# A change to a kernel

A Trainium2 kernel in Tile for eight cores. Each change is traced through the code before it is run; then its result is given, and at the end why.

## The inputs

From the reference program:

~~~python
D_MODEL = 1024
BATCH = 1
SEQ = 512
DEPTH = 2
GRID_W = 64
CTX_LEN = 256
EPS = 1e-6
N_HEADS = 8
N_KV_HEADS = 2
GQA_GROUP = N_HEADS // N_KV_HEADS
HEAD_DIM = 64
AXIS_DIM = HEAD_DIM // 2
ATT_W = N_HEADS * HEAD_DIM
KV_W = N_KV_HEADS * HEAD_DIM
ATT_SCALE = HEAD_DIM ** -0.5
ROPE_THETA = 10000.0
Q_BLOCK = 128
SC_W = 512
CONV_K = 3
HY_W = 512
HY_ORDER = 2
HY_BANDS = 16
HY_EMB = 1 + 2 * HY_BANDS
HY_FH = 64
HY_FAST_DECAY = 0.3
HY_SLOW_DECAY = 1.5
HY_DECAY_TARGET = 1e-2
PEER_HEADS = 8
PEER_NKEYS = 128
PEER_N = PEER_NKEYS * PEER_NKEYS
PEER_DK = 128
PEER_TOPK = 16
PEER_CHUNK = 128
Q0 = 0
K0 = Q0 + ATT_W
V0 = K0 + KV_W
SC0 = V0 + KV_W
HY0 = SC0 + 3 * SC_W
GT0 = HY0 + (HY_ORDER + 1) * HY_W
IN_W = GT0 + 3 * D_MODEL
kernel_name = 'hybrid_attn_conv_hyena_peer_dit'
~~~

The reference program's inputs, by name, type and shape, before any split over the cores:

~~~text
x: bfloat16 [1, 512, 1024]
c: bfloat16 [1, 1024]
ctx: bfloat16 [1, 256, 1024]
c_ctx: bfloat16 [1024]
w_mod: bfloat16 [2, 1024, 6144]
b_mod: bfloat16 [2, 6144]
g_norm1: bfloat16 [2, 1024]
g_norm2: bfloat16 [2, 1024]
w_in: bfloat16 [2, 1024, 6912]
q_gain: bfloat16 [2, 64]
k_gain: bfloat16 [2, 64]
sc_conv_w: bfloat16 [2, 3, 512]
hy_conv_w: bfloat16 [2, 3, 1536]
hy_conv_b: bfloat16 [2, 1536]
hy_w1: bfloat16 [2, 33, 64]
hy_b1: bfloat16 [2, 64]
hy_f1: bfloat16 [2, 64]
hy_w2: bfloat16 [2, 64, 64]
hy_b2: bfloat16 [2, 64]
hy_f2: bfloat16 [2, 64]
hy_w3: bfloat16 [2, 64, 2048]
hy_decay: bfloat16 [2, 2, 512]
hy_bias: bfloat16 [2, 2, 512]
w_br_att: bfloat16 [2, 512, 1024]
w_br_sc: bfloat16 [2, 512, 1024]
w_br_hy: bfloat16 [2, 512, 1024]
w_out: bfloat16 [2, 1024, 1024]
peer_wq: bfloat16 [2, 1024, 1024]
peer_subkeys: bfloat16 [2, 8, 2, 128, 64]
peer_u: bfloat16 [2, 16384, 1024]
peer_v: bfloat16 [2, 16384, 1024]
g_final: bfloat16 [1024]
~~~

## The kernel

This version passes the check below. Parts that the changes do not touch are left out, as marked.

~~~python
import math
import numpy as np
import concourse.bass as bass
from concourse import mybir
F32 = mybir.dt.float32
F16 = mybir.dt.float16
BF16 = mybir.dt.bfloat16
I32 = mybir.dt.int32
AF = mybir.ActivationFunctionType
OP = mybir.AluOpType
AX = mybir.AxisListType
RG = [list(range(8))]
# ... lines 13 to 39 left out
def _rope():
    inv = 10000.0 ** (-np.arange(0, 32, 2, dtype=np.float64) / 32)
    pos = np.arange(512)
    out = np.zeros((512, 2, 64))
    for half, p in enumerate((pos // 64, pos % 64)):
        ang = p[:, None] * inv[None, :]
        for k in range(2):
            s = slice(half * 32 + k * 16, half * 32 + k * 16 + 16)
            out[:, 0, s] = np.cos(ang)
            out[:, 1, s] = np.sin(ang) * (-1 if k == 0 else 1)
    full = np.zeros((8, 96, 2, 64))
    full[:, 0:64] = out.reshape(8, 64, 2, 64)
    full[:, 64:96, 0] = 1.0
    return np.ascontiguousarray(full.reshape(768, 128)).astype(np.float32)
def kernel(tc, ins, outs):
    nc = tc.nc
    out_ap = outs[0]
    pid = nc.sync.partition_id()
    V, S, G, T = nc.vector, nc.scalar, nc.gpsimd, nc.tensor
    def exch(dst, src, **kw):
        with tc.collective(replica_groups=RG, shared_outs=[dst], sems=1) as cc:
            (sem,) = cc.sems
            inc = cc.remote_dma_broadcast_einops(dst, src, remote_sem=sem, **kw)
            cc.wait_inc(sem, inc, acquire=[dst])
    class Coll:
# ... lines 65 to 68 left out
        def send(self, dst, src, **kw):
            sem = self.sems.pop(0)
            inc = self.cc.remote_dma_broadcast_einops(dst, src, remote_sem=sem, **kw)
            self.cc.wait_inc(sem, inc, acquire=[dst])
        def close(self):
            assert not self.sems
            self.cm.__exit__(None, None, None)
    from contextlib import ExitStack
    es = ExitStack()
    perm = es.enter_context(tc.tile_pool(name="perm", bufs=1))
    psum = es.enter_context(tc.tile_pool(name="psum", bufs=1, space=bass.MemoryType.PSUM))
    def ps(shape, dt=F32, bufs=8):
        return psum.tile(shape, dt, tag="ps", bufs=bufs, name="ps", padded_shape=None)
    def rsqrt_ip(pool, x, shape, tag):
        y = pool.tile(shape, F32, name=tag + "y", tag=tag + "y")
        t = pool.tile(shape, F32, name=tag + "t", tag=tag + "t")
        y, t = y[:], t[:]
        V.tensor_scalar(out=y.bitcast(I32), in0=x.bitcast(I32), scalar1=-0.5, scalar2=float(0x5F3759DF),
                        op0=OP.mult, op1=OP.add)
        for it in range(2):
# ... lines 89 to 97 stand in the diff
                    pattern=[[-1, 128]], channel_multiplier=1)
    identb = perm.tile([128, 128], BF16, name="identb")
    V.tensor_copy(identb[:], ident[:])
    identh = perm.tile([128, 128], F16, name="identh")
    V.tensor_copy(identh[:], ident[:])
    onesh = perm.tile([128, 128], F16, name="onesh")
    V.memset(onesh[:], 1.0)
    onesb = perm.tile([128, 128], BF16, name="onesb")
    V.memset(onesb[:], 1.0)
    rows = perm.tile([52, 128], BF16, name="rows")
    S.dma_start(rows[40:52, :], ins["b_mod"].rearrange("l (k p) -> (l k) p", p=128))
    S.dma_start(rows[0:16, :], ins["g_norm1"].rearrange("l (k p) -> (l k) p", p=128))
    S.dma_start(rows[16:32, :], ins["g_norm2"].rearrange("l (k p) -> (l k) p", p=128))
    S.dma_start(rows[32:40, :], ins["g_final"].rearrange("(k p) -> k p", p=128))
    iota128 = perm.tile([96, 128], I32, name="iota128")
    iotaX = perm.tile([128, 128, 8], F16, name="iotaX")
    vecs = perm.tile([128, 60], F32, name="vecs")
# ... lines 115 to 135 left out
    def load_wbr(l):
        t = perm.tile([128, 3, 4, 1024], BF16, tag="wbr", name="wbr")
        for i, br in enumerate(("w_br_att", "w_br_sc", "w_br_hy")):
            nc.sync.dma_start(t[:, i], ins[br][l].rearrange("(p q) d -> p q d", q=4))
        return t
    def load_rows(name, l, tag, dst=None):
        if dst is None:
            dst = perm.tile([128, 8, 1024], BF16, tag=tag, name=tag + "r")
        for i in range(2):
            nc.sync.dma_start(dst[:, 4 * i:4 * i + 4, :],
                              ins[name][l, 512 * i:512 * i + 512, :].rearrange("(k p) d -> p k d", p=128))
        return dst
    modT = [perm.tile([128, 48, 2], F32, name=f"modT{l}") for l in range(2)]
    boot = perm.tile([128, 16384], BF16, tag="uT", name="boot")
# ... lines 150 to 162 stand in the diff
    decb = fp0.tile([128, 2, 2, 64], BF16, name="decb")
# ... lines 164 to 170 stand in the diff
    for i in range(2):
        nc.sync.dma_start(wm0[:, 4 * i:4 * i + 4],
                          ins["w_mod"][0, 512 * i:512 * i + 512].rearrange("(k p) n -> p k n", p=128))
    xo = perm.tile([128, 1024], BF16, name="xo", tag="ust", bufs=3)
# ... lines 175 to 186 stand in the diff
    T.transpose(cp[:], sil[:], ident[0:16, 0:16])
    cpv = cp[:].rearrange("p (c k) -> p k c", c=2)
    V.tensor_copy(cT[:, :, 0:2], cpv)
    V.tensor_tensor(out=cT[:, :, 2:4], in0=cpv, in1=cT[:, :, 0:2], op=OP.subtract)
    def modulation(l, wm):
        mown = perm.tile([128, 6, 2], F32, name=f"mown{l}")
        mall = perm.tile([128, 8, 12], F32, name=f"mall{l}")
        mps = ps([128, 6, 4])
        for j in range(6):
            for k in range(8):
                T.matmul(mps[:, j, :], lhsT=wm[:, k, j * 128:(j + 1) * 128], rhs=cT[:, k, :],
                         start=(k == 0), stop=(k == 7))
        V.tensor_tensor(out=mown[:], in0=mps[:, :, 0:2],
                        in1=vecs[:, 40 + 6 * l:46 + 6 * l].unsqueeze(2).to_broadcast([128, 6, 2]), op=OP.add)
        V.tensor_tensor(out=mown[:], in0=mown[:], in1=mps[:, :, 2:4], op=OP.add)
        exch(mall[:], mown[:].rearrange("p j c -> p (j c)"), repeat="R p f -> S p R f")
        return mall
    def modulation_end(l, mall):
        m = modT[l]
        V.tensor_copy(m[:].rearrange("p (r j) c -> p r (j c)", r=8), mall[:])
        for base, row in ((8, 8 * l), (32, 16 + 8 * l)):
            sl = m[:, base:base + 8, :]
            V.tensor_scalar(out=sl, in0=sl, scalar1=1.0, scalar2=None, op0=OP.add)
            V.tensor_tensor(out=sl, in0=sl, in1=vecs[:, row:row + 8].unsqueeze(2).to_broadcast([128, 8, 2]),
# ... lines 211 to 219 stand in the diff
            t = pool.tile([128, 8, 96], F32, name=name, tag=name)
        V.tensor_copy(t[:, :, 0:64], modT[l][:, base:base + 8, 0:1].to_broadcast([128, 8, 64]))
# ... lines 222 to 287 stand in the diff
        filt[(l, L)] = K
        rn = rns[(l, L)].unsqueeze(1).to_broadcast([128, 2, 128])
        bias = hbias[:, l].rearrange("p o c -> p (o c)").unsqueeze(1).to_broadcast([128, 2, 128])
        for f2 in range(nt // 2):
            pk = ps([128, 2, 2, 128])
            for fi in range(2):
                f = f2 * 2 + fi
                for ri in range(2):
                    for t in range(nt):
                        T.matmul(pk[:, fi, ri], lhsT=fw[:, t, ri, f * 128:(f + 1) * 128], rhs=abs_[(l, L)][:, ri, t],
                                 start=(t == 0), stop=(t == nt - 1))
            Kf = K[:, 2 * f2:2 * f2 + 2].rearrange("p f i o c -> p f i (o c)")
            for i in range(2):
                V.tensor_tensor(out=Kf[:, :, i], in0=pk[:, :, i], in1=rn, op=OP.mult)
            V.tensor_tensor(out=Kf[:, :, 0], in0=Kf[:, :, 0], in1=bias, op=OP.add)
            S.activation(Kf[:, :, 2], Kf[:, :, 1], AF.Copy, scale=-1.0)
            yield
        filt_done[l].add(L)
    xT = perm.tile([128, 8, 96], F32, name="xT")
    def rstd_of(pool, src, n, mid=None):
        sq = pool.tile([128, 8, 96], BF16, name="sq", tag="sq")
# ... lines 309 to 315 left out
        V.tensor_scalar(out=r[:, 0:n], in0=pr[:, 0:n], scalar1=1.0 / 1024, scalar2=EPS, op0=OP.mult, op1=OP.add)
        rsqrt_ip(pool, r[:, 0:n], [128, n], "rq")
        return r
    def load_cw(l):
        cwr = perm.tile([8, 128], BF16, name="cwr", tag="cwr")
        V.memset(cwr[:], 0.0)
        hw, hb, sw = ins["hy_conv_w"], ins["hy_conv_b"], ins["sc_conv_w"]
        nc.sync.dma_start(cwr[0:3, 0:64], hw[l, :, bass.ds(pid * 64, 64)])
        nc.sync.dma_start(cwr[0:3, 64:128], hw[l, :, bass.ds(512 + pid * 64, 64)])
        nc.sync.dma_start(cwr[3:4, 0:64], hb[l:l + 1, bass.ds(pid * 64, 64)])
        nc.sync.dma_start(cwr[3:4, 64:128], hb[l:l + 1, bass.ds(512 + pid * 64, 64)])
        nc.sync.dma_start(cwr[4:7, 0:64], sw[l])
        nc.sync.dma_start(cwr[4:7, 64:128], hw[l, :, bass.ds(1024 + pid * 64, 64)])
        nc.sync.dma_start(cwr[7:8, 64:128], hb[l:l + 1, bass.ds(1024 + pid * 64, 64)])
        return cwr
    def own_qkv(l, pool, coll, dsts, hi, lo, mid=None):
        gain = pool.tile([96, 2, 64], BF16, name="gain")
        G.dma_start(gain[:, 0, :], ins["q_gain"][l].partition_broadcast(96))
# ... lines 334 to 341 stand in the diff
        gsw = gain[:].rearrange("p q (h k c) -> p q h k c", h=2, k=2)
        rsn = rope[:, 1].rearrange("p (h k c) -> p h k c", h=2, k=2)
        for q in range(2):
            for k in range(2):
                V.tensor_tensor(out=sg[:, q, :, k], in0=gsw[:, q, :, 1 - k], in1=rsn[:, :, k], op=OP.mult)
        w = wqkv_t[l]
        pq, pk = ps([96, 512]), ps([96, 256])
        for src, n2 in ((hi, 768), (lo, 640)):
            if src is None:
                continue
            last = src is lo or lo is None
            for dc in range(8):
                T.matmul(pq[:], lhsT=src[:, dc, :], rhs=w[:, dc, 0:512], start=(dc == 0 and src is hi),
# ... lines 355 to 361 stand in the diff
        V.reduce_sum(out=rs[:], in_=sq[:].rearrange("p (h c) -> p h c", c=64), axis=AX.X)
        V.tensor_scalar(out=rs[:], in0=rs[:], scalar1=1.0 / 64, scalar2=EPS, op0=OP.mult, op1=OP.add)
        rsqrt_ip(pool, rs[:], [96, 10], "rqo")
        xn = (pool.tile([96, 640], F32, name="xn")[:] if l else boot[0:96, 10752:12032].bitcast(F32)).rearrange(
            "p (h c) -> p h c", c=64)
        V.tensor_tensor(out=xn[:, 0:8], in0=pq[:].rearrange("p (h c) -> p h c", c=64),
# ... lines 368 to 380 stand in the diff
            m = b - a
            V.tensor_tensor(out=xr[:, a:b], in0=xn[:, a:b], in1=cg[:, q:q + 1].to_broadcast([96, m, 64]), op=OP.mult)
            for k in range(2):
                V.tensor_tensor(out=xwv[:, a:b, :, k], in0=xnv[:, a:b, :, 1 - k],
                                in1=sg[:, q, :, k].unsqueeze(1).to_broadcast([96, m, 2, 16]), op=OP.mult)
        V.tensor_tensor(out=xr, in0=xr, in1=xw[:], op=OP.add)
        if mid is not None:
# ... lines 388 to 396 stand in the diff
            pt = ps([64, 4, 96])
            for i in range(4):
                T.transpose(pt[:, i], xr[:, 4 * g + i], ident[0:96, 0:96])
            for dst, a, b in ((sL, 0, 64), (sC, 64, 96)):
                if dst is None:
                    continue
                S.activation(dst[0:64, 4 * g:4 * g + 4], pt[:, :, a:b], AF.Copy)
                if split:
                    V.tensor_tensor(out=dst[64:128, 4 * g:4 * g + 4], in0=pt[:, :, a:b],
                                    in1=dst[0:64, 4 * g:4 * g + 4], op=OP.subtract)
        pt = ps([64, 2, 96])
        for g in range(2):
            T.transpose(pt[:, g], xr[:, 8 + g], ident[0:96, 0:96])
# ... lines 410 to 415 left out
        qTL, qTC, kk, vv = dsts
# ... lines 417 to 419 left out
        coll.send(vv, vs[:], rearrange="R (q a) S f -> S (R a) q f", sizes={"a": 16})
        if split:
            coll.send(qTC, sC[:], **a2a)
    def open_start(l, apo):
        hall = perm.tile([128, 8, 8, 96], F16, tag="hall", name="hall")
        if l == 0:
            qTL = apo.tile([128, 8, 64], F16, name="qTL", tag="qTL")[:]
            qTC = apo.tile([128, 8, 32], F16, name="qTC", tag="qTC")[:]
            kk = apo.tile([128, 8, 192], F16, name="kk", tag="kk")[:]
            vv = apo.tile([128, 6, 64], F16, name="vv", tag="vv")[:]
            return hall, (qTL, qTC, kk, vv), Coll([hall[:], qTL, qTC, kk, vv])
        d = perm.tile([128, 3072], F16, tag="K0_512", name="dst1")
        qTL = d[0:64, 0:512].rearrange("p (r t) -> p r t", r=8)
# ... lines 433 to 439 stand in the diff
        ysend = apo.tile([64, 8, 3, nown], F16, name="ysend", tag="ysend")
        gsend = apo.tile([128, 8, 3, nown], F16, name="gsend", tag="gsend")
        qTL, qTC, kk, vv = qkv
        split = l == 0
        ko = kk.rearrange("p R (h q a) -> p h q R a", h=2 if split else 1, a=16)
        def attn():
            yield from attend([0, 1, 2, 3], [(0, 4), (4, 6)], [0, 1, 2, 3, 4, 5], ysend[:, :, 0, 0:64])
            if l == 0:
                yield from attend([4, 5], [(4, 6)], [4, 5], ysend[:, :, 0, 64:96])
        def attend(qtiles, kranges, ktiles, outs_):
            nk = sum(b - a for a, b in kranges) * 128
            nq = len(qtiles) * 128
            pT = ap.tile([128, 6, 512], F16, name="pT", tag="pT", bufs=1)
# ... lines 453 to 466 left out
            nxt = scores(qtiles[0])
            yield
            for qi, qt in enumerate(qtiles):
# ... lines 470 to 481 left out
                if qi + 1 < len(qtiles):
                    nxt = scores(qtiles[qi + 1])
# ... lines 484 to 502 left out
        def conv3(dst, src, w):
            S.activation(dst, src, AF.Identity, scale=cw[:, w + 1:w + 2], bias=cw[:, w + 3:w + 4])
            n = dst.shape[1]
            V.scalar_tensor_tensor(out=dst[:, 1:n], in0=src[:, 0:n - 1], scalar=cw[:, w:w + 1], in1=dst[:, 1:n],
                                   op0=OP.mult, op1=OP.add)
            V.scalar_tensor_tensor(out=dst[:, 0:n - 1], in0=src[:, 1:n], scalar=cw[:, w + 2:w + 3],
                                   in1=dst[:, 0:n - 1], op0=OP.mult, op1=OP.add)
        def convs(nm, N, t0, t1):
            nt = N // 128
            fw, iv = dft[N]
            def tl(shape, dt, name, bufs=1):
                return ap.tile(shape, dt, name=name + nm, tag=name + nm, bufs=bufs)
            def proj(c0):
                pp = ps([128, 512])
                for dc in range(8):
# ... lines 518 to 523 stand in the diff
            yield
            p3 = proj(256)
            cg = tl([64, N], F32, "cg")
            S.activation(cg[:], p3[0:64, 0:N], AF.Copy)
            bg = tl([64, N], F32, "bg")
            S.activation(bg[:], p3[64:128, 0:N], AF.Copy)
            yield
            p2 = proj(128)
            s2 = tl([128, N], F32, "s2")
            V.tensor_tensor(out=s2[0:64, :], in0=p2[0:64, 0:N], in1=cg[:], op=OP.mult)
            S.activation(s2[64:128, :], p2[64:128, 0:N], AF.Copy)
            c2 = tl([128, N], F32, "c2")
            conv3(c2[:], s2[:], 4)
# ... lines 537 to 545 stand in the diff
                hall2 = perm.tile([128, 8, 8, nown], F16, tag="hall", name="hall2")
                coll = Coll([gr[:], yr[:], hall2[:]])
                mstate.update(coll=coll, hall=hall2)
                coll.send(gr[:].rearrange("p r b t -> p r (b t)"), gsend[:].rearrange("p s b t -> p s (b t)"),
                          rearrange="R p S f -> S p R f")
            while N not in filt_done[l]:
                yield
            K = filt[(l, N)]
            ptv = ps([128, nt, 128])
            for t in range(nt):
                T.transpose(ptv[:, t], c1[:, t * 128:(t + 1) * 128], ident[:])
            nz = 2 if l == 0 else 1
            zin = tl([128, nt, 2, 64], F16, "zin", 2)
# ... lines 559 to 564 left out
            for o in range(2):
# ... lines 566 to 584 left out
                if o == 0:
# ... lines 586 to 596 left out
                    if nz == 2:
                        V.tensor_tensor(out=zin[:, :, 1], in0=z1[:], in1=zin[:, :, 0], op=OP.subtract)
                    yield
                else:
                    py = ps([128, 512])
                    for f in range(nt):
                        for ri in range(2):
                            T.matmul(py[:, 0:N], lhsT=Y[:, f, ri, :], rhs=iv[:, f, ri, :],
                                     start=(f == 0 and ri == 0), stop=(f == nt - 1 and ri == 1))
                    V.scalar_tensor_tensor(out=ysend[:, :, 2, t0:t1],
                                           in0=py[64:128, 0:N].rearrange("p (s t) -> p s t", s=8), scalar=1.0 / N,
                                           in1=c2[64:128, :].rearrange("p (s t) -> p s t", s=8),
                                           op0=OP.mult, op1=OP.mult)
        gr = apo.tile([128, 8, 3, nown], F16, name="gr", tag="gr")
# ... lines 611 to 619 stand in the diff
                            rearrange="R (a q) S f -> S (R a) q f", sizes={"a": 16})
        wo = load_rows("w_out", l, "w_in")
        gt1 = expand(ap, l, GT1, n, "gt1x")
        sub = perm.tile([128, 1024], BF16, tag="ust", bufs=3, name="sub")
        subv = sub[:].rearrange("p (h q d) -> p h q d", h=8, q=2)
        nc.sync.dma_start(subv, ins["peer_subkeys"][l].rearrange("h p n d -> n h p d"))
        ufill = load_u(l)
        take(ufill, 3)
        wbr = wbr_t[l]
        acc = ap.tile([128, 8, n], F32, name="macc", tag="macc")
        mm = ap.tile([128, 8, n], F16, name="mm", tag="mm")
        for br in range(3):
            pms = [ps([128, 4, n]) for _ in range(2)]
# ... lines 633 to 671 left out
    def norm_mod(pool, l, sc, sh, n, name, hilo=False, nt_=None):
# ... lines 673 to 679 left out
        V.tensor_tensor(out=t[:, :, 0:n], in0=t[:, :, 0:n], in1=r[:, 0:n].unsqueeze(1).to_broadcast([128, 8, n]),
                        op=OP.mult)
# ... lines 682 to 685 left out
        lo = pool.tile([128, 8, n], F16, name=name + "lo", tag=name + "lo")
        V.tensor_tensor(out=t[:, :, 0:n], in0=t[:, :, 0:n], in1=b[:, :, 0:n], op=OP.add)
        V.tensor_copy(h[:], t[:, :, 0:n])
        V.tensor_tensor(out=lo[:], in0=t[:, :, 0:n], in1=h[:], op=OP.subtract)
# ... lines 690 to 708 left out
        v = perm.tile([128, 16, 1024], BF16, tag="vt", name="vt")
# ... lines 710 to 713 left out
    def take(gen, k):
        for _ in range(k):
            next(gen, None)
    def interleave(gens):
        gens = list(gens)
        while gens:
            for g in list(gens):
                try:
                    next(g)
                except StopIteration:
                    gens.remove(g)
    def peer(l, ufill, mstate):
        n = 96 if l == 0 else 64
        hn = n // 4
        with tc.tile_pool(name=f"peer{l}", bufs=1) as pp:
            h2 = norm_mod(pp, l, SC2, SH2, n, "h2")
            hall = mstate["hall"]
# ... lines 731 to 803 left out
            tp = scr[0:n, 4688:4816].rearrange("p (h k) -> p h k", h=8)
# ... lines 805 to 849 left out
            GT = pp.tile([128, 4, 8, 16, hn], F16, name="GT", tag="GT")
            coll = Coll([GT[:]], 4)
            for c in range(4):
                Gs = pw[:, (c % 2) * 3072:(c % 2) * 3072 + 128 * hn].bitcast(F16).rearrange("p (i t) -> p i t", t=hn)
                for b in range(hn // 8):
                    t0 = c * hn + b * 8
# ... lines 856 to 862 left out
                    for q in range(2):
                        pg = ps([128, 4, 128])
# ... lines 865 to 883 left out
            coll = Coll([fsr[:]], 4)
# ... lines 885 to 892 left out
            for p in range(4):
                fs, fr = fsr[:, p, 0], fsr[:, p, 1]
                for d2 in range(2):
                    dc = p * 2 + d2
                    for th in range(2):
                        po = ps([128, 4, n])
                        for j in range(16):
                            T.matmul(po[:], lhsT=v[:, j, dc * 128:(dc + 1) * 128], rhs=ga[:, j, th * 4:th * 4 + 4],
                                     start=(j == 0), stop=(j == 15))
                        if th:
                            V.tensor_copy(fs[:, th * 4:th * 4 + 4, d2, :], po[:])
                        else:
                            S.activation(fs[:, th * 4:th * 4 + 4, d2, :], po[:], AF.Copy)
                coll.send(fr.rearrange("p r k t -> p r (k t)"), fs.rearrange("p s k t -> p s (k t)"),
                          rearrange="R p S f -> S p R f")
                if p == 3:
                    coll.close()
                    nxt = open_next(l)
                if p:
# ... lines 912 to 919 stand in the diff
            n = L // 128 * 2 * L
            views = []
            for i, arr in enumerate((a, b)):
                nc.sync.dma_start(t[:, o:o + n], nc.inline_tensor(arr.reshape(128, n), name=f"dft{l}_{L}_{i}")[:, :])
                views.append(t[:, o:o + n].rearrange("p (a b c) -> p a b c", b=2, c=L))
                o += n
            res[L] = tuple(views)
        return res
    filt_done = {0: set(), 1: set()}
# ... lines 929 to 963 stand in the diff
        yall = perm.tile([64, 8, 1024], BF16, tag="w_in", name="yall")
        return yall, Coll([yall[:]])
    def mod1():
        for _ in range(2):
            yield
        mall = modulation(1, wm1)
        wbr_t[0] = load_wbr(0)
        for _ in range(6):
            yield
        modulation_end(1, mall)
# ... lines 974 to 980 stand in the diff
        t = boot[:, 6144:7680].bitcast(F32).rearrange("p (k t) -> p k t", k=8)
        h = boot[:, 7680:8448].bitcast(F16).rearrange("p (k t) -> p k t", k=8)
        lo = boot[:, 8448:9216].bitcast(F16).rearrange("p (k t) -> p k t", k=8)
        V.tensor_tensor(out=t, in0=xT[:], in1=r0[:].unsqueeze(1).to_broadcast([128, 8, 96]), op=OP.mult)
        for base, op in ((SC1, OP.mult), (SH1, OP.add)):
            for c, (a, b) in enumerate(((0, 64), (64, 96))):
                V.tensor_tensor(out=t[:, :, a:b], in0=t[:, :, a:b],
                                in1=modT[0][:, base:base + 8, c:c + 1].to_broadcast([128, 8, b - a]), op=op)
# ... lines 989 to 1008 stand in the diff
        apo = att0 if l == 0 else att_p[l].__enter__()
# ... lines 1010 to 1029 stand in the diff
        nxt = peer(l, ufill, mixed[3])
    with tc.tile_pool(name="fin", bufs=1) as fp:
        r = rstd_of(fp, xT[:, :, 0:64], 64)
        yo = fp.tile([128, 8, 64], F32, name="yo")
        V.tensor_tensor(out=yo[:], in0=xT[:, :, 0:64], in1=r[:, 0:64].unsqueeze(1).to_broadcast([128, 8, 64]), op=OP.mult)
        yb = fp.tile([128, 8, 64], BF16, name="yb")
        V.tensor_tensor(out=yb[:], in0=yo[:], in1=vecs[:, 32:40].unsqueeze(2).to_broadcast([128, 8, 64]), op=OP.mult)
        pt = ps([64, 8, 128], BF16)
        for dc in range(8):
            T.transpose(pt[:, dc], yb[:, dc], identb[:])
        yt = fp.tile([64, 1024], BF16, name="yt")
        V.tensor_copy(yt[:].rearrange("p (k f) -> p k f", k=8), pt[:])
        yall, coll = nxt
# ... lines 1043 to 1047 left out
~~~

## The check

Each version is built for the chip and then run in the instruction-level simulator with its race detector on. The run must end, and the outputs must be finite and agree with the reference within bounds. A version can fail by a data race, a semaphore race, a deadlock, NaN or inf, wrong values, a read of memory that it has not written, or a refusal by the build. The simulator fills memory that was never written with NaN and refuses most reads of bytes that still belong to an earlier tile. Tile gives a tile its slot at its first write; tiles of one tag take their slots in the order in which the code first writes them, while other ready work may be reordered; a deadlock over slots is found when the kernel is built. The race detector takes semaphore waits and drains, with what follows from them, as order. Queue order serves between TensorE's matmuls and transposes, except in the row-tile case below; on another engine it does not order a compute instruction's write after an earlier compute instruction's read, whatever the distance. It also counts as data races, when nothing orders them, two engines on one PSUM bank and 32-partition quadrant, reads included; two matmuls from different row tiles of one tiling mode into one bank and quadrant; and two Pool instructions in which different Q7 cores both read or both write the same 16 partitions, the cores being counted from each operand's start partition. A wait on an engine's compute instruction covers its earlier compute instructions. Most reads of SBUF or PSUM bytes last written under another tensor's name are refused, padding included.

## Change 1, to the kernel above

~~~diff
--- before.py
+++ after.py
@@ -89,9 +89,9 @@
             V.tensor_tensor(out=t, in0=y, in1=y, op=OP.mult)
             V.scalar_tensor_tensor(out=t, in0=t, scalar=-0.5, in1=x, op0=OP.mult, op1=OP.mult)
             V.scalar_tensor_tensor(out=y if it < 1 else x, in0=t, scalar=1.5, in1=y, op0=OP.add, op1=OP.mult)
-    rowh = perm.tile([8, 64], BF16, name="rowh")
+    rowh = perm.tile([4, 128], BF16, name="rowh")
     for i, nm in enumerate(("hy_b1", "hy_f1", "hy_b2", "hy_f2")):
-        G.dma_start(rowh[2 * i:2 * i + 2, :], ins[nm][:, :])
+        G.dma_start(rowh[i:i + 1, :].rearrange("o (l n) -> o l n", l=2), ins[nm].rearrange("(o l) n -> o l n", o=1))
     ident = perm.tile([128, 128], F32, name="ident")
     G.memset(ident[:], 0.0)
     G.affine_select(out=ident[:], in_=ident[:], compare_op=OP.not_equal, fill=1.0, base=0,
@@ -150,13 +150,18 @@
     wm0 = boot[:, 0:6144].rearrange("p (k n) -> p k n", k=8)
     att_p = {0: tc.tile_pool(name="att0", bufs=1), 1: tc.tile_pool(name="att1", bufs=1)}
     att0 = att_p[0].__enter__()
+    own0 = tc.tile_pool(name="own0", bufs=1)
+    own0p = own0.__enter__()
     filt0 = tc.tile_pool(name="filt0", bufs=1)
     fp0 = filt0.__enter__()
     zt = fp0.tile([33, 768], F32, name="zt")
     S.dma_start(zt[:], nc.inline_tensor(np.concatenate([_ztab(512), _ztab(256)], 1), name="zt")[:, :])
-    w12b = fp0.tile([64, 2, 2, 64], BF16, name="w12b")
-    S.dma_start(w12b[0:33, :, 0], ins["hy_w1"].rearrange("l k n -> k l n"))
-    S.dma_start(w12b[:, :, 1], ins["hy_w2"].rearrange("l k n -> k l n"))
+    w1b = fp0.tile([33, 2, 64], BF16, name="w1b")
+    S.dma_start(w1b[:], ins["hy_w1"].rearrange("l k n -> k l n"))
+    w2b = fp0.tile([128, 128], BF16, name="w2b")
+    V.memset(w2b[:], 0.0)
+    for l in range(2):
+        S.dma_start(w2b[64 * l:64 * l + 64, 64 * l:64 * l + 64], ins["hy_w2"][l])
     tt = np.concatenate([np.linspace(0.0, 1.0, L, dtype=np.float32).reshape(-1, 128) for L in (512, 256)], 0).T
     tneg = fp0.tile([128, 6], F32, name="tneg")
     S.dma_start(tneg[:], nc.inline_tensor(np.ascontiguousarray(-tt), name="tneg")[:, :])
@@ -164,7 +169,7 @@
     S.dma_start(decb[:], ins["hy_decay"][:, :, :].partition_broadcast(128))
     hbias = perm.tile([128, 2, 2, 64], BF16, name="hbias")
     S.dma_start(hbias[:], ins["hy_bias"][:, :, :].partition_broadcast(128))
-    w3b = fp0.tile([64, 2, 256], BF16, name="w3b")
+    w3b = fp0.tile([128, 256], BF16, name="w3b")
     crow = perm.tile([16, 128], BF16, name="crow")
     nc.sync.dma_start(crow[0:8, :], ins["c"].rearrange("o (k p) -> (o k) p", p=128))
     nc.sync.dma_start(crow[8:16, :], ins["c_ctx"].rearrange("(k p) -> k p", p=128))
@@ -175,12 +180,12 @@
     nc.sync.dma_start(xo[0:64, :], ins["x"][0, bass.ds(pid * 64, 64), :])
     nc.sync.dma_start(xo[64:96, :], ins["ctx"][0, bass.ds(pid * 32, 32), :])
     for l in range(2):
-        nc.sync.dma_start(w3b[:, l].rearrange("p (o n) -> p o n", o=4),
+        nc.sync.dma_start(w3b[64 * l:64 * l + 64, :].rearrange("p (o n) -> p o n", o=4),
                           ins["hy_w3"][l].rearrange("k (o n) -> k o n", o=4)[:, :, bass.ds(pid * 64, 64)])
     cT = perm.tile([128, 8, 4], F16, name="cT")
-    th = perm.tile([16, 128], F32, name="th")
+    th = fp0.tile([16, 128], F32, name="th")
     S.activation(th[:], crow[:], AF.Tanh, scale=0.5)
-    sil = perm.tile([16, 128], F32, name="sil")
+    sil = fp0.tile([16, 128], F32, name="sil")
     V.tensor_scalar(out=sil[:], in0=th[:], scalar1=1.0, scalar2=0.5, op0=OP.add, op1=OP.mult)
     V.tensor_tensor(out=sil[:], in0=sil[:], in1=crow[:], op=OP.mult)
     cp = ps([128, 16])
@@ -211,9 +216,8 @@
                             op=OP.mult)
     vecp = ps([128, 60], BF16)
     T.transpose(vecp[:, 0:52], rows[:], identb[0:52, 0:52])
-    T.transpose(vecp[0:64, 52:60], rowh[:], identb[0:8, 0:8])
-    V.tensor_copy(vecs[:, 0:52], vecp[:, 0:52])
-    V.tensor_copy(vecs[0:64, 52:60], vecp[0:64, 52:60])
+    T.transpose(vecp[:, 52:56], rowh[:], identb[0:4, 0:4])
+    V.tensor_copy(vecs[:, 0:56], vecp[:, 0:56])
     SH1, SC1, GT1, SH2, SC2, GT2 = 0, 8, 16, 24, 32, 40
     def expand(pool, l, base, n, name, t=None):
         if t is None:
@@ -222,66 +226,77 @@
         if n == 96:
             V.tensor_copy(t[:, :, 64:96], modT[l][:, base:base + 8, 1:2].to_broadcast([128, 8, 32]))
         return t
-    w12f = fp0.tile([64, 2, 2, 64], F32, name="w12f")
-    V.tensor_copy(w12f[0:33, :, 0], w12b[0:33, :, 0])
-    V.tensor_copy(w12f[:, :, 1], w12b[:, :, 1])
-    w3f = fp0.tile([64, 2, 256], F32, name="w3f")
-    V.tensor_copy(w3f[:], w3b[:])
-    ff = fp0.tile([64, 4], F32, name="ff")
+    w1f = fp0.tile([33, 128], F32, name="w1f")
+    V.tensor_copy(w1f[:], w1b[:].rearrange("p l n -> p (l n)"))
+    w2f = fp0.tile([128, 128], F32, name="w2f")
+    V.tensor_copy(w2f[:], w2b[:])
+    ff = fp0.tile([128, 4], F32, name="ff")
     for i in range(2):
-        V.tensor_scalar(out=ff[:, 2 * i:2 * i + 2], in0=vecs[0:64, 54 + 4 * i:56 + 4 * i], scalar1=1.0 / (2 * math.pi),
+        V.tensor_scalar(out=ff[:, 2 * i:2 * i + 1], in0=vecs[:, 53 + 2 * i:54 + 2 * i], scalar1=1.0 / (2 * math.pi),
                         scalar2=None, op0=OP.mult)
+        V.tensor_tensor(out=ff[:, 2 * i + 1:2 * i + 2], in0=vecs[:, 52 + 2 * i:53 + 2 * i],
+                        in1=ff[:, 2 * i:2 * i + 1], op=OP.mult)
     adec = fp0.tile([128, 2, 2, 64], F32, name="adec")
     S.activation(adec[:], decb[:], AF.Abs)
     filt = {}
-    def filter_taps(l):
-        segs = [(0, 512), (512, 256)] if l == 0 else [(0, 512)]
-        W = 768 if l == 0 else 512
-        nt = W // 128
-        cur, kk = zt, 33
+    def filter_taps():
+        win = fp0.tile([128, 6, 4, 64], F32, name="win")
+        for t in range(6):
+            nl = 2 if t < 4 else 1
+            S.activation(win[:, t, 0:2 * nl], adec[:, 0:nl].rearrange("p l o c -> p (l o) c"), AF.Exp,
+                         scale=tneg[:, t:t + 1])
         M = 12582912.0
+        cur, w = zt, w1f
         for st in range(2):
-            u = fp0.tile([64, 768], F32, name="u", tag="u")
-            for o, L in segs:
-                pz = ps([64, L])
-                T.matmul(pz[:], lhsT=w12f[0:kk, l, st], rhs=cur[0:kk, o:o + L], start=True, stop=True)
-                V.tensor_scalar(out=u[:, o:o + L], in0=pz[:], scalar1=vecs[0:64, 52 + 4 * st + l:53 + 4 * st + l],
-                                scalar2=ff[:, 2 * st + l:2 * st + l + 1], op0=OP.add, op1=OP.mult)
-            kq = fp0.tile([64, 768], F32, name="kq", tag="kq")
-            V.tensor_scalar(out=kq[:, 0:W], in0=u[:, 0:W], scalar1=M, scalar2=None, op0=OP.add)
-            V.scalar_tensor_tensor(out=u[:, 0:W], in0=kq[:, 0:W], scalar=M, in1=u[:, 0:W],
-                                   op0=OP.subtract, op1=OP.subtract)
-            hs = fp0.tile([64, 768], F32, name="hs", tag="hs", bufs=2)
-            S.activation(hs[:, 0:W], u[:, 0:W], AF.Sin, scale=-6.283185)
-            cur, kk = hs, 64
+            u = fp0.tile([128, 768], F32, name="u", tag="u")
+            for o, L in ((0, 512), (512, 256)):
+                pz = ps([128, L])
+                T.matmul(pz[:], lhsT=w[:], rhs=cur[:, o:o + L], start=True, stop=True)
+                S.activation(u[:, o:o + L], pz[:], AF.Identity, scale=ff[:, 2 * st:2 * st + 1],
+                             bias=ff[:, 2 * st + 1:2 * st + 2])
+            kq = fp0.tile([128, 768], F32, name="kq", tag="kq")
+            V.tensor_scalar(out=kq[:], in0=u[:], scalar1=M, scalar2=None, op0=OP.add)
+            V.scalar_tensor_tensor(out=u[:], in0=kq[:], scalar=M, in1=u[:], op0=OP.subtract, op1=OP.subtract)
+            hs = fp0.tile([128, 768], F16 if st else F32, name="hs", tag=f"hs{st}")
+            S.activation(hs[:], u[:], AF.Sin, scale=-6.283185)
+            cur, w = hs, w2f
             yield
-        hm = fp0.tile([128, 6, 2, 2, 64], F32, name="hm", tag="u")
-        for t in range(nt):
-            ph = ps([128, 256])
-            T.matmul(ph[:], lhsT=cur[:, t * 128:(t + 1) * 128], rhs=w3f[:, l], start=True, stop=True)
-            win = fp0.tile([128, 2, 64], F32, name="win", tag="win", bufs=2)
-            S.activation(win[:], adec[:, l], AF.Exp, scale=tneg[:, t:t + 1])
-            V.tensor_tensor(out=hm[:, t], in0=ph[:].rearrange("p (o d c) -> p o d c", o=2, d=2),
-                            in1=win[:].unsqueeze(2).to_broadcast([128, 2, 2, 64]), op=OP.mult)
-            if t % 2:
-                yield
-        habs = fp0.tile([128, 6, 256], F16, name="habs", tag="kq")
-        S.activation(habs[:, 0:nt], hm[:, 0:nt].rearrange("p t o d c -> p t (o d c)"), AF.Abs)
-        for o, L in segs:
-            t0, n = o // 128, L // 128
-            pn = ps([128, 256])
-            for t in range(n):
-                T.matmul(pn[:], lhsT=onesh[:], rhs=habs[:, t0 + t], start=(t == 0), stop=(t == n - 1))
-            rn = rns[(l, L)].rearrange("p (o c) -> p o c", o=2)
-            pnv = pn[:].rearrange("p (o d c) -> p o d c", o=2, d=2)
-            V.tensor_copy(rn, pnv[:, :, 0, :])
-            V.tensor_tensor(out=rn, in0=rn, in1=pnv[:, :, 1, :], op=OP.add)
-            V.reciprocal(rn, rn)
-            V.memset(hm[0:1, t0, :, 1, :], 0.0)
-            for i, op in enumerate((OP.add, OP.subtract)):
-                V.tensor_tensor(out=abs_[(l, L)][:, i].rearrange("p t (o c) -> p t o c", o=2),
-                                in0=hm[:, t0:t0 + n, :, 0, :], in1=hm[:, t0:t0 + n, :, 1, :], op=op)
-            yield
+        hmL = hm_[:, 0:2048].rearrange("p (t l o d c) -> p t l o d c", t=4, l=2, o=2, d=2)
+        hmC = hm_[:, 2048:2560].rearrange("p (t o d c) -> p t o d c", t=2, o=2, d=2)
+        habs = fp0.tile([128, 10, 2, 2, 64], F16, name="habs", tag="u")
+        for t in range(5):
+            ph = ps([128, 512])
+            for i, (l, tt_) in enumerate(((0, t), (1, t)) if t < 4 else ((0, 4), (0, 5))):
+                T.matmul(ph[:, i * 256:(i + 1) * 256], lhsT=cur[64 * l:64 * l + 64, tt_ * 128:(tt_ + 1) * 128],
+                         rhs=w3b[64 * l:64 * l + 64, :], start=True, stop=True)
+            wv = win[:, t] if t < 4 else win[:, 4:6, 0:2]
+            if t < 4:
+                V.tensor_tensor(out=hmL[:, t].rearrange("p l o d c -> p (l o) d c"),
+                                in0=ph[:].rearrange("p (a d c) -> p a d c", a=4, d=2),
+                                in1=win[:, t].unsqueeze(2).to_broadcast([128, 4, 2, 64]), op=OP.mult)
+            else:
+                for i in range(2):
+                    V.tensor_tensor(out=hmC[:, i], in0=ph[:, 256 * i:256 * i + 256].rearrange(
+                        "p (a d c) -> p a d c", a=2, d=2),
+                        in1=win[:, 4 + i, 0:2].unsqueeze(2).to_broadcast([128, 2, 2, 64]), op=OP.mult)
+        S.activation(habs[:].rearrange("p a o d c -> p (a o d c)"), hm_[:], AF.Abs)
+        yield
+        pn = ps([128, 3, 2, 64])
+        for l in range(2):
+            for i in range(8):
+                T.matmul(pn[:, l], lhsT=onesh[:], rhs=habs[:, 2 * (i // 2) + l, :, i % 2, :], start=(i == 0), stop=(i == 7))
+        for i in range(4):
+            T.matmul(pn[:, 2], lhsT=onesh[:], rhs=habs[:, 8 + i // 2, :, i % 2, :], start=(i == 0), stop=(i == 3))
+        V.memset(hmL[0:1, 0, :, :, 1, :], 0.0)
+        V.memset(hmC[0:1, 0, :, 1, :], 0.0)
+        for i, op in enumerate((OP.add, OP.subtract)):
+            V.tensor_tensor(out=absL[:, i].rearrange("p t l (o c) -> p (t l o) c", o=2),
+                            in0=hmL[:, :, :, :, 0, :].rearrange("p t l o c -> p (t l o) c"),
+                            in1=hmL[:, :, :, :, 1, :].rearrange("p t l o c -> p (t l o) c"), op=op)
+            V.tensor_tensor(out=absC[:, i].rearrange("p t (o c) -> p (t o) c", o=2),
+                            in0=hmC[:, :, :, 0, :].rearrange("p t o c -> p (t o) c"),
+                            in1=hmC[:, :, :, 1, :].rearrange("p t o c -> p (t o) c"), op=op)
+        V.reciprocal(rnall, pn[:].rearrange("p a o c -> p (a o c)"))
     def filter_dft(l, L, fw):
         nt = L // 128
         K = perm.tile([128, nt, 3, 2, 64], F32, name=f"K{l}_{L}")
@@ -334,8 +349,15 @@
         G.dma_start(gain[:, 1, :], ins["k_gain"][l].partition_broadcast(96))
         rope = (pool.tile([96, 128], F32, name="rope")[:] if l else boot[0:96, 12032:12288].bitcast(F32)).rearrange(
             "p (a c) -> p a c", a=2)
-        nc.sync.dma_start(rope.rearrange("p a c -> p (a c)"),
-                          nc.inline_tensor(_rope(), name=f"rope{l}")[bass.ds(pid * 96, 96), :])
+        if l:
+            nc.sync.dma_start(rope.rearrange("p a c -> p (a c)"),
+                              nc.inline_tensor(_rope(), name=f"rope{l}")[bass.ds(pid * 96, 96), :])
+        def tile_at(o, p, sh, dt, name):
+            if l:
+                return pool.tile([p] + sh, dt, name=name, tag="sqo" if name == "xw" else name)
+            m = int(np.prod(sh)) * (2 if dt == F32 else 1)
+            v = boot[0:p, o:o + m].bitcast(dt)
+            return v.rearrange("p (a b) -> p a b", a=sh[0]) if len(sh) == 2 else v
         cg = pool.tile([96, 2, 64], F32, name="cg")
         V.tensor_tensor(out=cg[:], in0=gain[:], in1=rope[:, 0:1].to_broadcast([96, 2, 64]), op=OP.mult)
         sg = pool.tile([96, 2, 2, 2, 16], F32, name="sg")
@@ -355,7 +377,7 @@
                          stop=(dc == 7 and last))
                 T.matmul(pk[:, 0:n2 - 512], lhsT=src[:, dc, :], rhs=w[:, dc, 512:n2], start=(dc == 0 and src is hi),
                          stop=(dc == 7 and last))
-        sq = pool.tile([96, 640], F32, name="sqo")
+        sq = tile_at(0, 96, [640], F32, "sqo")
         S.activation(sq[:, 0:512], pq[:], AF.Square)
         S.activation(sq[:, 512:640], pk[:, 0:128], AF.Square)
         rs = pool.tile([96, 10], F32, name="rso")
@@ -368,13 +390,13 @@
                         in1=rs[:, 0:8].unsqueeze(2).to_broadcast([96, 8, 64]), op=OP.mult)
         V.tensor_tensor(out=xn[:, 8:10], in0=pk[:, 0:128].rearrange("p (h c) -> p h c", c=64),
                         in1=rs[:, 8:10].unsqueeze(2).to_broadcast([96, 2, 64]), op=OP.mult)
-        vs = pool.tile([96, 8, 64], F16, name="vs")
+        vs = tile_at(1280, 96, [8, 64], F16, "vs")
         for g in range(2):
             S.activation(vs[:, 4 * g:4 * g + 4], pk[:, 128 + 64 * g:192 + 64 * g].unsqueeze(1).to_broadcast([96, 4, 64]),
                          AF.Copy)
-        xr = (pool.tile([96, 640], F32, name="xr")[:] if l else boot[0:96, 9216:10496].bitcast(F32)).rearrange(
+        xr = (pool.tile([96, 640], F32, name="xr", tag="GT")[:] if l else boot[0:96, 9216:10496].bitcast(F32)).rearrange(
             "p (h c) -> p h c", c=64)
-        xw = pool.tile([96, 10, 64], F32, name="xw", tag="sqo")
+        xw = tile_at(0, 96, [10, 64], F32, "xw")
         xnv = xn.rearrange("p h (e k c) -> p h e k c", e=2, k=2)
         xwv = xw[:].rearrange("p h (e k c) -> p h e k c", e=2, k=2)
         for q, (a, b) in enumerate(((0, 8), (8, 10))):
@@ -388,9 +410,9 @@
             mid()
         split = lo is not None
         kd, kw = (128, 192) if split else (64, 96)
-        sL = pool.tile([kd, 8, 64], F16, name="sL")
-        sC = pool.tile([kd, 8, 32], F16, name="sC") if split else None
-        sK = pool.tile([kd, 8, kw], F16, name="sK")
+        sL = tile_at(1792, kd, [8, 64], F16, "sL")
+        sC = tile_at(2304, kd, [8, 32], F16, "sC") if split else None
+        sK = tile_at(2560, kd, [8, kw], F16, "sK")
         if split:
             G.memset(sK[64:128, :, 96:192], 0.0)
         for g in range(2):
@@ -433,7 +455,7 @@
         kk = d[0:64, 512:1280].rearrange("p (r t) -> p r t", r=8)
         vv = d[:, 1280:1664].rearrange("p (q t) -> p q t", q=6)
         return hall, (qTL, None, kk, vv), Coll([hall[:], d[:]], 4)
-    def mix(l, apo, ap, hall, qkv, dft, cwr):
+    def mix(l, apo, ap, hall, qkv, dft, cwr, fillers):
         nown = 96 if l == 0 else 64
         wi = w_in_t[l]
         seqs = [("L", 512, 0, 64, 1)] + ([("C", 256, 64, 96, 0)] if l == 0 else [])
@@ -518,6 +540,10 @@
                     T.matmul(pp[:, 0:N], lhsT=wi[:, dc, c0:c0 + 128], rhs=hall[:, :, dc, t0:t1],
                              start=(dc == 0), stop=(dc == 7))
                 return pp
+            for b in range(3):
+                pg = proj(384 + 128 * b)
+                S.activation(gsend[:, :, b, t0:t1], pg[:, 0:N].rearrange("p (s t) -> p s t", s=8), AF.Tanh, scale=0.5)
+                yield
             p1 = proj(0)
             c1 = tl([128, N], F32, "c1")
             conv3(c1[:], p1[:, 0:N], 0)
@@ -537,9 +563,7 @@
             yield
             V.tensor_tensor(out=ysend[:, :, 1, t0:t1], in0=c2[0:64, :].rearrange("p (s t) -> p s t", s=8),
                             in1=bg[:].rearrange("p (s t) -> p s t", s=8), op=OP.mult)
-            for b in range(3):
-                pg = proj(384 + 128 * b)
-                S.activation(gsend[:, :, b, t0:t1], pg[:, 0:N].rearrange("p (s t) -> p s t", s=8), AF.Tanh, scale=0.5)
+            while not started:
                 yield
             gates_left.pop()
             if not gates_left:
@@ -611,9 +635,18 @@
         yr = apo.tile([128, 4, 3, nown], F16, name="yr", tag="yr")
         mstate = {}
         gates_left = list(seqs)
-        gens = [attn()] + [convs(nm, N, t0, t1) for nm, N, t0, t1, _ in seqs] + fillers
-        interleave(gens)
-        return ysend, gr, yr, mstate
+        started = []
+        cv = [convs(nm, N, t0, t1) for nm, N, t0, t1, _ in seqs]
+        class run:
+            @staticmethod
+            def early():
+                for g in cv:
+                    take(g, 3)
+            @staticmethod
+            def rest():
+                started.append(1)
+                interleave([attn()] + cv + fillers)
+        return run, (ysend, gr, yr, mstate)
     def merge(l, ap, ysend, gr, yr, mstate):
         n = 96 if l == 0 else 64
         mstate["coll"].send(yr[:].rearrange("p q b t -> p q (b t)"), ysend[:].rearrange("p s b t -> p s (b t)"),
@@ -912,8 +945,9 @@
                     reduce_piece(p - 1)
             reduce_piece(3)
         return nxt
-    def dft_tiles(l):
-        t = perm.tile([128, 16384], F16, tag="vt", name="dftt")
+    def dft_tiles(l, t=None):
+        if t is None:
+            t = perm.tile([128, 16384], F16, tag="vt", name="dftt")
         res, o = {}, 6144
         for L in ((512, 256) if l == 0 else (512,)):
             a, b = _dft(L)
@@ -929,35 +963,33 @@
     wbr_t, wq_t = {}, {}
     fillers = []
     tail = boot[:, 12288:16384]
-    abs_, rns, o = {}, {}, 0
-    for key in ((0, 512), (0, 256), (1, 512)):
-        n = key[1] // 128
-        abs_[key] = tail[:, o:o + 256 * n].bitcast(F16).rearrange("p (i t c) -> p i t c", i=2, c=128)
-        o += 256 * n
-        rns[key] = tail[:, o:o + 256].bitcast(F32)
-        o += 256
-    assert o <= 4096
+    absL = tail[:, 0:2048].bitcast(F16).rearrange("p (i t l c) -> p i t l c", i=2, t=4, c=128)
+    absC = tail[:, 2048:2560].bitcast(F16).rearrange("p (i t c) -> p i t c", i=2, c=128)
+    rnall = tail[:, 2560:3328].bitcast(F32)
+    abs_ = {(0, 512): absL[:, :, :, 0], (1, 512): absL[:, :, :, 1], (0, 256): absC}
+    rns = {(0, 512): rnall[:, 0:128], (1, 512): rnall[:, 128:256], (0, 256): rnall[:, 256:384]}
     wb0 = perm.tile([128, 12288], BF16, tag="wbr", name="wm1")
     G.tensor_copy(wb0[0:1, 6144:6145], wm0[0:1, 7, 0:1])
     G.tensor_copy(wb0[0:1, 6144 + 3072:6145 + 3072], wm0[0:1, 7, 0:1])
     wqkv_t = {0: load_wqkv(0, wb0[:, 6144:12288].rearrange("p (k n) -> p k n", k=8))}
     cwr = load_cw(0)
+    rope0 = boot[0:96, 12032:12288].bitcast(F32)
+    nc.sync.dma_start(rope0, nc.inline_tensor(_rope(), name="rope0")[bass.ds(pid * 96, 96), :])
     wm1 = wb0[:, 0:6144].rearrange("p (k n) -> p k n", k=8)
-    tp0, tp1 = filter_taps(0), filter_taps(1)
-    next(tp0)
-    next(tp1)
+    dftt0 = perm.tile([128, 16384], F16, tag="vt", name="dftt")
+    hm_ = dftt0[:, 0:5120].bitcast(F32)
+    tp = filter_taps()
+    next(tp)
     mall0 = modulation(0, wm0)
     pxo = ps([128, 8, 96], BF16)
     for dc in range(8):
         T.transpose(pxo[:, dc], xo[0:96, dc * 128:(dc + 1) * 128], identb[0:96, 0:96])
     V.tensor_copy(xT[:], pxo[:])
-    own0 = tc.tile_pool(name="own0", bufs=1)
-    own0p = own0.__enter__()
     r0 = rstd_of(own0p, xT[:], 96)
     load_w_in(0, wb0[0:1, 12287:12288])
-    dft0 = dft_tiles(0)
-    G.tensor_copy(wm1[0:1, 0, 0:1], wb0[0:1, 12287:12288])
-    nc.sync.dma_start(wm1, ins["w_mod"][1].rearrange("(k p) n -> p k n", p=128))
+    for _ in tp:
+        pass
+    filt0.__exit__(None, None, None)
     def open_next(l):
         if l == 0:
             return open_start(1, None)
@@ -974,7 +1006,7 @@
     def gather_h(coll, hall, h):
         coll.send(hall[:].rearrange("p r k t -> p r (k t)"), h.rearrange("p k t -> p (k t)"),
                   repeat="R p f -> S p R f")
-    def start_first(apo):
+    def start_first(apo, ap):
         pool = own0p
         hall, dsts, coll = open_start(0, apo)
         modulation_end(0, mall0)
@@ -989,20 +1021,30 @@
         V.tensor_copy(h, t)
         V.tensor_tensor(out=lo, in0=t, in1=h, op=OP.subtract)
         gather_h(coll, hall, h)
-        next(tp0)
-        next(tp1)
-        own_qkv(0, pool, coll, dsts, h, lo, lambda: interleave([tp0]))
+        G.tensor_copy(dftt0[0:1, 6144:6145], h[0:1, 0, 0:1])
+        dft0 = dft_tiles(0, dftt0)
+        G.tensor_copy(wm1[0:1, 0, 0:1], h[0:1, 0, 0:1])
+        nc.sync.dma_start(wm1, ins["w_mod"][1].rearrange("(k p) n -> p k n", p=128))
+        fillers = [filter_dft(0, 512, dft0[512][0]), filter_dft(0, 256, dft0[256][0]),
+                   filter_dft(1, 512, dft0[512][0]), mod1()]
+        run, mixed = mix(0, apo, ap, hall, dsts, dft0, cwr, fillers)
+        own_qkv(0, pool, coll, dsts, h, lo, lambda: run.early())
         coll.close()
-        interleave([tp1])
-        own0.__exit__(None, None, None)
-        return hall, dsts
-    def start_second(apo, hall, dsts, coll):
+        G.iota(iota128[:], pattern=[[1, 128]], base=0, channel_multiplier=0)
+        G.iota(iotaX[:], pattern=[[1, 128], [0, 8]], base=0, channel_multiplier=0,
+               allow_small_or_imprecise_dtypes=True)
+        run.rest()
+        return mixed
+    def start_second(apo, ap, dft, cwr, hall, dsts, coll):
         with tc.tile_pool(name="own1", bufs=1) as pool:
             h = norm_mod(pool, 1, SC1, SH1, 96, "h1")
             gather_h(coll, hall, h[:])
-            own_qkv(1, pool, coll, dsts, h, None)
+            run, mixed = mix(1, apo, ap, hall, dsts, dft, cwr, [])
+            own_qkv(1, pool, coll, dsts, h, None, lambda: run.early())
             coll.close()
-        return hall, dsts
+            wbr_t[1] = load_wbr(1)
+        run.rest()
+        return mixed
     for l in range(2):
         if l:
             dft = dft_tiles(1)
@@ -1010,20 +1052,10 @@
         if True:
             if l:
                 cwr = load_cw(1)
-            hall, qkv = start_second(apo, *nxt) if l else start_first(apo)
-            fillers = []
+            with tc.tile_pool(name=f"mix{l}", bufs=1) as ap:
+                mixed = start_second(apo, ap, dft, cwr, *nxt) if l else start_first(apo, ap)
             if l == 0:
-                dft = dft0
-                filt0.__exit__(None, None, None)
-                G.iota(iota128[:], pattern=[[1, 128]], base=0, channel_multiplier=0)
-                G.iota(iotaX[:], pattern=[[1, 128], [0, 8]], base=0, channel_multiplier=0,
-                       allow_small_or_imprecise_dtypes=True)
-                fillers = [filter_dft(0, 512, dft[512][0]), filter_dft(0, 256, dft[256][0]),
-                           filter_dft(1, 512, dft[512][0]), mod1()]
-            else:
-                wbr_t[1] = load_wbr(1)
-            with tc.tile_pool(name=f"mix{l}", bufs=1) as ap:
-                mixed = mix(l, apo, ap, hall, qkv, dft, cwr)
+                own0.__exit__(None, None, None)
             with tc.tile_pool(name=f"mrg{l}", bufs=1) as ap:
                 ufill = merge(l, ap, *mixed)
         att_p[l].__exit__(None, None, None)
~~~

### Trace

1. The diff, hunk by hunk.
 - `rowh` becomes [4,128], one row per vector.
 - Pool `own0` opens before `filt0`; `w12b` splits into `w1b` [33,2,64] and block-diagonal `w2b` [128,128].
 - `w3b` becomes [128,256], layer l on partitions 64l to 64l+63; `th` and `sil` move to `fp0`.
 - `vecp` and `vecs` use columns 52:56.
 - `filter_taps` is rewritten for both layers at once: tags "u", "kq", "hs0", "hs1", PSUM tiles `pz`, `ph`, `pn`, and SBUF views `hm_`, `absL`, `absC`, `rnall`.
 - `own_qkv` places layer 0's scratch in `boot` through `tile_at`; `xr` gets tag "GT" for layer 1.
 - `mix` returns `run` with `early` and `rest`; the gates move to the front of `convs`.
 - `dft_tiles` takes a tile; `tail` is laid out anew; `dftt0` (tag "vt") is shared by `hm_` and the DFT tables.
 - `start_first`, `start_second` and the main loop are reordered.

2. `rowh` and `vecs`. Row i holds one vector as (l n): 2 × 64 = 128 values, all four rows written by DMA. The transpose gives [128,4] in `vecp[:, 52:56]`, and `vecs` receives columns 0:56. Columns are b1=52, f1=53, b2=54, f2=55. For i=0, `ff[:,0]` is column 53 over 2π and `ff[:,1]` is column 52 times that. For i=1 the columns are 55 and 54. Partition 64l+n carries layer l, which matches the stacked rows. The identity `scale*z + bias` = f(z+b)/2π holds. This closes.

3. The first two stages. `w1f` is [33,128] with columns (l n); `zt` is [33,768]. The stage 0 output is [128,512] F32, one bank, then [128,256]. Stage 1 uses `w2f` with K=128. Is every byte of `w2b` written? `V.memset(w2b[:], 0.0)` covers it, and the two DMAs overwrite the 64×64 diagonal blocks, an overlap that Tile orders. The off-diagonal zeros keep the layers separate. `hs` is F32 for st=0 and F16 for st=1. Both stages close.

4. The third stage. The lines are `ph = ps([128, 512])` and
 `T.matmul(ph[:, i * 256:(i + 1) * 256], lhsT=cur[64 * l:64 * l + 64, ...], rhs=w3b[64 * l:64 * l + 64, :], start=True, stop=True)`.
 F16 against BF16 operands is also the pairing in `modulation` (`wm` BF16, `cT` F16), so the builder takes it. Are the two matmuls in one bank?
 - `ph` holds 512 F32 = 2048 bytes per partition, exactly one 2 KiB bank.
 - t=0, i=0, l=0: K=64 on partitions 0 to 63, so row tile 0; output partitions 0 to 127, columns 0:256.
 - t=0, i=1, l=1: K=64 on partitions 64 to 127, so row tile 64; output partitions 0 to 127, columns 256:512 of the same bank.
 - t=1, 2 and 3 repeat this. t=4 uses l=0 twice, so one row tile only.

5. Does anything order the pair at t=0? No instruction on another engine stands between them. The next access is V's multiply into `hmL[:, t]`, which waits for both but separates neither from the other. Both are TensorE instructions, and the check takes queue order between those except across row tiles. Tile gives two TensorE instructions queue order only.
 The Trainium skill's PSUM page says that different row tiles cannot access one PSUM bank at the same time and that software must synchronise them; two such writes into one bank × quadrant raise a collision. Disjoint columns do not help, because the unit is the bank and quadrant. Both matmuls contract 64 rows with 128 output partitions, so the tiling mode is the same. All four quadrants are shared.

6. Could the first matmul be taken as a full-array one? Its operands have 64 partitions starting at 0; the other starts at 64. The TensorE page says the row position follows from where the operands start in SBUF, and describes MATMULs of distinct row groups as running concurrently. So the suspicion stands as a data race on every schedule, on each of the first four trips.

7. The accumulation bits in `ph`. The second `start=True` clears the bits of the bank, not the data, and the first group is already complete with one matmul, so no value is lost by that. Values are not the fault here.

8. Normalisation. `habs` index 2t+l matches `hmL` (t l o d c), 4×2×2×2×64 = 2048 columns, then 512 for `hmC`. `pn[:, l]` takes blocks 0,2,4,6 plus l over d=0,1: eight matmuls with start at i=0 and stop at i=7. The three groups in one bank run one after the other, each closed before the next start, and all contract 128 rows. `V.reciprocal(rnall, ...)` reads 384 columns, all written. The zeroing of `hmL[0:1, 0, :, :, 1, :]` follows the `Abs` read and is ordered by Tile. The sums close.

9. `boot` and `dftt0`. Layer 0's scratch runs 0:1280 (`sq`, `xw`), 1280:1792, 1792:2304, 2304:2560, 2560:4096, all inside the old `wm0`, whose reads in `modulation` come earlier; `t` starts at 6144. `rope0` at 12032:12288 ends where `tail` starts, and `tail` now uses 3328 of 4096. `hm_` ends at 5120 and the DFT tables start at 6144, so there is no overlap.

10. Pools and generators. The stack is `att0`, `own0`, `filt0`; `filt0` exits, `mix0` opens and closes, then `own0` exits: last in, first out. `early` takes three yields per conv, one per gate, so each stops right after its third gate; `started` is set before `interleave`, so `while not started` does not spin. `absL`, `hm_` and `rnall` exist before `next(tp)`. `own1` closes inside `mix1`. The bodies of `norm_mod` and `attend` are partly left out; nothing printed shows a cycle or a refused operand.

11. Weighing. The one fault found is certain on any schedule and needs no data dependence: `ph` takes two row tiles' writes into one bank and the same quadrants, unordered. It arises in `filter_taps`, before the first layer's attention. The forecast is a data race reported on the `ph` bank between the l=0 and l=1 matmuls.

Verdict before the run: it fails with a data race (chance of passing: 4 in 100).

### Result

The version failed with a data race.

~~~text
concourse.bass_interp.WorkerRaceCondition: Worker process crashed during simulation: 1 (exit code 1), 2 (exit code 1), 3 (exit code 1), 4 (exit code 1), 5 (exit code 1), 6 (exit code 1), 7 (exit code 1), 8 (exit code 1)
Worker 1 raised bass_rust.PsumBankConflict: PSUM bank conflict (core 0): PE WRITE(ps_340) and the earlier PE WRITE(ps_340) both use PSUM bank 0, partitions 0-31, and nothing orders them: the earlier instruction is PE instruction #139 and engine PE is only synchronized with PE instructions through #137. PSUM collision: two Tensor Engine matmuls from different row tiles (stationary operands at SBUF partitions 0 and 64, tiling mode 64x128) write the same PSUM bank quadrant (partitions 0-127 and 0-127) without ordering. The PE array runs different row tiles of one tiling mode concurrently; on trn2 [cut]
Prior Instruction I-341 :  PE Matmult wait:S[DMAHW1_88]>=48 out=[dt.float32@ps_340_set:[[512, 128], [1, 256]]] in=[dt.bfloat16@w3b_154_set:[[256, 64], [1, 256]], dt.float16@hs_337_set:[[768, 64], [1, 128]]] start_tensor_calc=True stop_tensor_calc=True tile_size=(64, 128) tile_position=(0, 0) ldweights=False  update:S[PE_88]++1 layer=timed_kernel
Current Instruction I-342 :  PE Matmult wait:S[DMAHW2_88]>=48 out=[dt.float32@ps_340_set+256:[[512, 128], [1, 256]]] in=[dt.bfloat16@w3b_154_set+16384:[[256, 64], [1, 256]], dt.float16@hs_337_set+49152:[[768, 64], [1, 128]]] start_tensor_calc=True stop_tensor_calc=True tile_size=(64, 128) tile_position=(64, 0) ldweights=False  update:S[PE_88]++1 layer=timed_kernel
Prior Instruction Traceback:
File "kernel.py", line 990, in kernel
for _ in tp:
File "kernel.py", line 270, in filter_taps
T.matmul(ph[:, i * 256:(i + 1) * 256], lhsT=cur[64 * l:64 * l + 64, tt_ * 128:(tt_ + 1) * 128],
~~~

## Trying a fix

Steps 4 to 6 found this: ps_340 is `ph`, I-341 the l=0 matmul at tile_position (0, 0), I-342 the l=1 matmul at (64, 0), both in mode 64x128. A repair can keep the two row tiles out of one bank: each matmul gets its own `ps` tile.

~~~diff
--- before.py
+++ after.py
@@ -266,18 +266,12 @@
         habs = fp0.tile([128, 10, 2, 2, 64], F16, name="habs", tag="u")
         for t in range(5):
-            ph = ps([128, 512])
             for i, (l, tt_) in enumerate(((0, t), (1, t)) if t < 4 else ((0, 4), (0, 5))):
-                T.matmul(ph[:, i * 256:(i + 1) * 256], lhsT=cur[64 * l:64 * l + 64, tt_ * 128:(tt_ + 1) * 128],
+                ph = ps([128, 256])
+                T.matmul(ph[:], lhsT=cur[64 * l:64 * l + 64, tt_ * 128:(tt_ + 1) * 128],
                          rhs=w3b[64 * l:64 * l + 64, :], start=True, stop=True)
-            wv = win[:, t] if t < 4 else win[:, 4:6, 0:2]
-            if t < 4:
-                V.tensor_tensor(out=hmL[:, t].rearrange("p l o d c -> p (l o) d c"),
-                                in0=ph[:].rearrange("p (a d c) -> p a d c", a=4, d=2),
-                                in1=win[:, t].unsqueeze(2).to_broadcast([128, 4, 2, 64]), op=OP.mult)
-            else:
-                for i in range(2):
-                    V.tensor_tensor(out=hmC[:, i], in0=ph[:, 256 * i:256 * i + 256].rearrange(
-                        "p (a d c) -> p a d c", a=2, d=2),
-                        in1=win[:, 4 + i, 0:2].unsqueeze(2).to_broadcast([128, 2, 2, 64]), op=OP.mult)
+                V.tensor_tensor(out=hmL[:, t, l] if t < 4 else hmC[:, i],
+                                in0=ph[:].rearrange("p (a d c) -> p a d c", a=2, d=2),
+                                in1=win[:, tt_, 2 * l:2 * l + 2].unsqueeze(2).to_broadcast([128, 2, 2, 64]),
+                                op=OP.mult)
         S.activation(habs[:].rearrange("p a o d c -> p (a o d c)"), hm_[:], AF.Abs)
         yield
~~~

Two live PSUM tiles share no bank, and a reused slot waits for the multiply that read it, so no two row tiles meet unordered. `win[:, tt_, 2 * l:2 * l + 2]` selects the same window columns as before. Ten `ph` tiles replace five within the eight buffers, each released after one read, so a slot cycle is unlikely. The larger risk is a later fault in the reordered mixing code, which the first run never reached. Chance of passing: 70 in 100.

The patched version passed the check.

The run confirms that separate `ph` tiles remove the race and that the forecast's later fault did not appear in the simulator; the patched version was not run on a chip. The patch cures the fault and adds no wait between the two layers' matmuls. It gives up the shared bank and, for t below 4, the one multiply over both layers: ten multiplies fill `hmL` and `hmC` instead of six. The stacked weights and joint first two stages stay.

## Why change 1 failed

The Trainium skill's PSUM page gives the deciding rule: different row tiles of one tiling mode may not write one bank and quadrant unordered, and disjoint columns do not help. Before the change both operands of the third stage, `cur` and `w3f[:, l]`, started at partition 0, so one row tile wrote each `ph`. A chip would show the fault too: that page reports error 1004, measured on trn2 at four or more fp32 columns per matmul; here each has 256.

The trace in hindsight. The forecast of the trace was right, and steps 4 to 6 decided it.

Step 10 touched left-out parts of `norm_mod` and `attend`. The first result settles the `ph` pair only. The later steps, on `boot`, pool order and `early`, are supported by the patched version's pass, as far as the simulator goes.

To carry over. When a change makes matmuls of one tiling mode start their operands at different row tiles, as with two halves on partitions 0 to 63 and 64 to 127, check whether they write one PSUM bank and quadrant with nothing but queue order between them; disjoint columns do not separate row tiles. Separate banks, or a wait between the two, do.
